# A change to a kernel

A Trainium2 kernel in raw Bass. Each change is traced through the code before it is run; then its result is given, and at the end why.

## The inputs

From the reference program:

~~~python
D_MODEL = 1024
BATCH = 1
SEQ = 512
DEPTH = 2
HEAD_DIM = 64
A_GROUPS = ((128, 1), (512, 4), (2048, 16))
A_HEADS_PER_GROUP = 4
A_N_GROUPS = len(A_GROUPS)
A_WIDTH = A_N_GROUPS * A_HEADS_PER_GROUP * HEAD_DIM
A_OUT = A_HEADS_PER_GROUP * HEAD_DIM
BLK = 128
B_CHUNK = 128
B_GROUPS = 4
B_WIDTH = 512
B_GROUP_DIM = B_WIDTH // B_GROUPS
C_WINDOWS = (2, 4, 8, 16)
C_GROUPS = len(C_WINDOWS)
C_WIDTH = 512
C_GROUP_DIM = C_WIDTH // C_GROUPS
N_BRANCH = 3
D_FF = 2816
EPS = 1e-6
Q_OFF = 0
K_OFF = Q_OFF + A_WIDTH
V_OFF = K_OFF + A_WIDTH
UB_OFF = V_OFF + A_WIDTH
VB_OFF = UB_OFF + B_WIDTH
C_OFF = VB_OFF + B_WIDTH
G_OFF = C_OFF + C_WIDTH
IN_WIDTH = G_OFF + N_BRANCH * D_MODEL
kernel_name = "hybrid_dilated_gmlp_pool_macaron"
_drawn_inputs = setup_inputs
def setup_inputs(seed: int = 0) -> dict:
    key = jax.random.key(seed)
    ks = jax.random.split(key, 32)
    f32 = jnp.float32
    nrm = lambda k, shape, fan_in: jax.random.normal(k, shape, f32) * (fan_in ** -0.5)
    gain = lambda k, shape: 1.0 + 0.05 * jax.random.normal(k, shape, f32)
    small = lambda k, shape: 0.01 * jax.random.normal(k, shape, f32)
    L = DEPTH
    return {
        "x": jax.random.normal(ks[0], (BATCH, SEQ, D_MODEL), f32),
        "ffn1_norm": gain(ks[1], (L, D_MODEL)),
        "ffn1_w_gate": nrm(ks[2], (L, D_MODEL, D_FF), D_MODEL),
        "ffn1_w_up": nrm(ks[3], (L, D_MODEL, D_FF), D_MODEL),
        "ffn1_w_down": nrm(ks[4], (L, D_FF, D_MODEL), D_FF),
        "mix_norm": gain(ks[5], (L, D_MODEL)),
        "w_in": nrm(ks[6], (L, D_MODEL, IN_WIDTH), D_MODEL),
        "b_gate": small(ks[7], (L, N_BRANCH * D_MODEL)),
        "b_ln_g": gain(ks[8], (L, B_WIDTH)),
        "b_ln_b": small(ks[9], (L, B_WIDTH)),
        "b_w_s": nrm(ks[10], (L, B_GROUPS, B_CHUNK, B_CHUNK), B_CHUNK),
        "b_b_s": gain(ks[11], (L, B_GROUPS, B_CHUNK)),
        "c_w": nrm(ks[12], (L, C_GROUPS, C_GROUP_DIM, C_GROUP_DIM), C_GROUP_DIM),
        "c_scale": gain(ks[13], (L, C_GROUPS, C_GROUP_DIM)),
        "w_proj_a": nrm(ks[14], (L, A_OUT, D_MODEL), A_OUT),
        "w_proj_b": nrm(ks[15], (L, B_WIDTH, D_MODEL), B_WIDTH),
        "w_proj_c": nrm(ks[16], (L, C_WIDTH, D_MODEL), C_WIDTH),
        "w_out": nrm(ks[17], (L, D_MODEL, D_MODEL), D_MODEL),
        "ffn2_norm": gain(ks[18], (L, D_MODEL)),
        "ffn2_w_gate": nrm(ks[19], (L, D_MODEL, D_FF), D_MODEL),
        "ffn2_w_up": nrm(ks[20], (L, D_MODEL, D_FF), D_MODEL),
        "ffn2_w_down": nrm(ks[21], (L, D_FF, D_MODEL), D_FF),
        "final_norm": gain(ks[22], (D_MODEL,)),
    }
def setup_inputs(seed=0):
    import zlib
    import numpy as np
    out = dict(_drawn_inputs(seed))
    spreads = {}
    factors = {'b_gate': 8.0,
     'b_ln_g': 4.196,
     'b_ln_b': 31.628,
     'b_b_s': 2.793,
     'c_scale': 2.969,
     'ffn2_norm': 3.483}
    for name, (base, spread) in spreads.items():
        noise = np.random.default_rng([zlib.crc32(name.encode()), seed]).standard_normal(out[name].shape)
        drawn = base * np.exp(spread * noise) if base else spread * noise
        out[name] = __import__('jax').numpy.asarray(drawn.astype(out[name].dtype))
    for name, factor in factors.items():
        out[name] = (out[name] * factor).astype(out[name].dtype)
    return out
~~~

## The kernel

This version passes the check below. Parts that the changes do not touch are left out, as marked.

~~~python
from contextlib import ExitStack, contextmanager
import concourse.bass as bass
from concourse import mybir
F32 = mybir.dt.float32
F32R = mybir.dt.float32r
BF16 = mybir.dt.bfloat16
I32 = mybir.dt.int32
ALU = mybir.AluOpType
ACT = mybir.ActivationFunctionType
P = 128
EPS = 1e-6
HEAD_DIM = 64
HEADS = 4
GROUPS = 3
# ... lines 15 to 20 left out
UNIT_K = 8
UNIT_N = 256
class Count:
    def __init__(self, start=0):
        self.base, self.local, self.outer = start, 0, []
    def next(self, n=1):
        self.local += n
        return self.base + self.local
    def now(self, more=0):
        return self.base + (self.local + more)
    def enter(self, i, per):
        self.outer.append((self.base, self.local))
        self.base, self.local = self.base + self.local + i * per, 0
    def leave(self, rounds, per):
        base, local = self.outer.pop()
        self.base, self.local = base, local + rounds * per
# ... lines 37 to 46 left out
def trunk(nc, x, ffn1_norm, ffn1_w_gate, ffn1_w_up, ffn1_w_down, mix_norm, w_in, b_gate, b_ln_g,
# ... lines 48 to 51 left out
    KD = D // P
# ... lines 53 to 66 left out
    HQ = P // 2
# ... lines 68 to 80 left out
    with ExitStack() as ctx:
# ... lines 82 to 84 left out
        KB_ = 1024
        xT = at("xT", 0, KD * S)
        h_hi = at("h_hi", 16 * KB_, KD * S, F32R)
        h_lo = at("h_lo", 32 * KB_, KD * S, F32R)
        raw = [at(f"raw{s}", (48 + 8 * s) * KB_, UNIT_K * UNIT_N) for s in range(2)]
        w_hi = [at(f"w_hi{s}", (64 + 16 * s) * KB_, UNIT_K * UNIT_N, F32R) for s in range(2)]
        w_lo = [at(f"w_lo{s}", (72 + 16 * s) * KB_, UNIT_K * UNIT_N, F32R) for s in range(2)]
        rstd = at("rstd", 96 * KB_, S)
        acc = at("acc", 98 * KB_, S)
# ... lines 94 to 102 left out
        small = at("small", 117 * KB_ + 512, P)
# ... lines 104 to 168 left out
        assert N_VEC <= P
        psum = [ctx.enter_context(nc.psum_tensor(f"psum{s}", [P, 2 * S], F32)) for s in range(2)]
        side = [ctx.enter_context(nc.psum_tensor(f"side{s}", [P, 2 * S], F32)) for s in range(2)]
        def sem(name):
            return ctx.enter_context(nc.semaphore(name))
# ... lines 174 to 189 left out
        hi_made = sem("hi_made")
        split_made = sem("split_made")
# ... lines 192 to 239 left out
        part_made = sem("part_made")
        product_done = sem("product_done")
# ... lines 242 to 256 stand in the diff
            i = index7(n)
            return ((raw7, raw[1 - s0], raw[s0])[i % 3], (raw7_lo, raw_lo[1 - s0], raw_lo[s0])[i % 3],
                    t7_sum[s0][i % 3], t7_lo[s0][i % 3], (hi7_0, hi7_1[s0])[i % 2])
        def home_d(d, w):
            return w, w_hi[w] if d else hi_d, w_lo[w]
# ... lines 262 to 268 left out
        def _(sp):
            counts = dict(split_made=Count())
            def first_quarters():
                counts["split_made"].next()
                for q in range(D_PAIRS):
                    a = slice(q * 2 * UNIT_N, (q + 1) * 2 * UNIT_N)
                    sp.dma_start(raw[0][:, a].rearrange("p (k n) -> p k n", n=UNIT_N),
# ... lines 276 to 288 left out
            def load(parts):
                slot = load.slot
                sp.wait_ge(split_made, counts["split_made"].next())
                n = sum(src.shape[2] for src in parts)
                dst = raw[slot][:, 0:UNIT_K * n].rearrange("p (k n) -> p k n", n=n)
                for c, src in reversed(list(enumerate(parts))):
                    w = src.shape[2]
                    sp.dma_start(dst[:, 0:src.shape[1], c * w:(c + 1) * w], src).then_inc(raw_loaded[slot], 16)
                load.slot = 1 - slot
            load.slot = 0
# ... lines 299 to 304 left out
            def load_ffn(layer, w_gate, w_up, w_down, opened):
                s0 = 1 - load.slot if opened else load.slot
                g0 = counts["split_made"].now() - opened
                load7.dst = (raw7, raw[1 - s0], raw[s0])
                def split_of(n):
                    sp.wait_ge(split_made, g0 + n + 3)
# ... lines 311 to 317 left out
                for b, (p0, p1) in enumerate(PART_PAIRS):
                    for j in range(2 * (p1 - p0)):
# ... lines 320 to 325 left out
                        else:
                            free7[n][0](free7[n][1])
                            load7(src, index7(n))
                            counts["split_made"].next()
                            load.slot = 1 - load.slot
                    k0, k1 = DOWN_K[b]
                    for d in range(D_PAIRS):
# ... lines 333 to 345 left out
                        load.slot = 1 - load.slot
            load.slot = 1
            for layer in range(DEPTH):
# ... lines 349 to 352 left out
                for u in range(GROUPS):
                    load([view(w_in, layer, V_OFF + u * UNIT_N, UNIT_N)])
                for jp in range(2):
                    for a in QK_UNITS:
                        views = [view(w_in, layer, (Q_OFF if c < GROUPS else K_OFF) + (c % GROUPS) * A_OUT + jp * P, P)
# ... lines 358 to 369 left out
                with rounds(sp, D_PAIRS - 1, counts, split_made=6) as i:
                    load_merge(i * UNIT_N + UNIT_N)
                with rounds(sp, D_PAIRS // 2, counts, split_made=2) as half:
# ... lines 373 to 382 left out
        def _(pool):
# ... lines 384 to 404 left out
            for r in range(RES):
# ... lines 406 to 417 left out
                m1 = masks[:, r * KEYS + NEAR:r * KEYS + NEAR + P]
                nc.gpsimd.affine_select(out=m1, in_=m1, compare_op=ALU.is_ge, fill=MASKED, base=0,
                                        pattern=[[-1, P]], channel_multiplier=1).then_inc(mask_step, 1)
# ... lines 421 to 429 stand in the diff
                                           "vb", "p", "pT", "head", "y", "merged", "unit7", "s", "acc_split")}
            counts["unit"] = Count(2)
# ... lines 432 to 438 left out
            def unit():
                pe.wait_ge(split_made, counts["unit"].next())
                slot = pe_slot[0]
                pe_slot[0] = 1 - slot
                return w_hi[slot], w_lo[slot]
# ... lines 444 to 462 left out
            def one_column(o, w):
                whi, wlo = w
                for k in range(KD):
                    for n, (l, r) in enumerate(((whi, h_hi), (whi, h_lo), (wlo, h_hi))):
# ... lines 467 to 472 left out
            def norm_sums(by_token):
                first = counts["acc"].now() == 0
                pe.wait_ge(acc_ready, counts["acc"].next(1 + KD))
                o = begin_side(0)
                if first:
                    mm = nc.tensor.matmul(o[:, 0:S], ones[:, :], acc[:, :], start=True, stop=True)
# ... lines 479 to 485 left out
            def token_sums(o, at_col):
                for t in range(TILES):
                    mm = nc.tensor.matmul(o[:, at_col + t:at_col + t + 1], acc[:, t * P:(t + 1) * P], ones[:, 0:1],
                                          start=True, stop=True)
                return mm
            def open_ffn():
                o = begin(0)
                columns(o, unit(), h_hi, h_lo, range(KD), True, True, need=need_h).then_inc(unit_done, 1)
# ... lines 494 to 500 left out
            def unit7(n, s0):
                s = n % 2
                o, o2 = begin(s), begin_side(s)
                _, w_lo_, _, t, hi = buffers7(n, s0)
# ... lines 505 to 523 left out
            def ffn():
# ... lines 525 to 528 left out
                for n in range(2, 2 * PART_PAIRS[0][1]):
                    columns(begin(n % 2), unit(), h_hi, h_lo, range(KD), True, True).then_inc(unit_done, 1)
# ... lines 531 to 586 left out
            for layer in range(DEPTH):
                ffn()
                o = begin(0)
                columns(o, unit(), h_hi, h_lo, range(KD), True, True, need=need_h).then_inc(unit_done, 1)
# ... lines 591 to 598 left out
                columns(o, unit(), h_hi, h_lo, range(KD), True, True).then_inc(unit_done, 1)
# ... lines 600 to 607 left out
                for u in range(2):
                    o = begin(u)
                    columns(o, unit(), h_hi, h_lo, range(KD), True, True).then_inc(unit_done, 1)
# ... lines 611 to 641 left out
                for u in range(GROUPS):
                    columns(begin(u % 2), unit(), h_hi, h_lo, range(KD), True, True).then_inc(unit_done, 1)
# ... lines 644 to 649 left out
                for s in (1, 0):
                    columns(begin(s), unit(), h_hi, h_lo, range(KD), True, True).then_inc(unit_done, 1)
# ... lines 652 to 654 left out
                for c in range(2):
                    one_column(o[:, c * S:(c + 1) * S], unit()).then_inc(unit_done, 1)
# ... lines 657 to 710 left out
                def value_pair(n):
# ... lines 712 to 715 left out
                    parts = ((0, 1, P, 0, P), (0, 2, 2 * P, 0, P), (0, 0, 0, 0, HQ), (0, 3, HQ, HQ, P),
                             (1, r, NEAR, 0, P), (2, r, NEAR + P, 0, P))
                    for m, (g, t, c0, q0, q1) in enumerate(parts):
                        for b in range(2):
                            col = t * A_WIDTH + g * A_OUT + (2 * jp + b) * HEAD_DIM
                            mm = nc.tensor.matmul(side[1][rows_of(b), KEYS + q0:KEYS + q1], v[:, col:col + HEAD_DIM],
                                                  pT[b][:, c0:c0 + q1 - q0], start=(m == 0), stop=(m == len(parts) - 1))
                            if m == len(parts) - 1:
# ... lines 724 to 733 left out
                def project(last_head=False):
                    columns(begin(1), unit(), yb_hi, yb_lo, range(KB), True, True).then_inc(unit_done, 1)
                    if last_head:
                        pe.wait_ge(head_made, counts["head"].now(1))
                    columns(begin(0), unit(), ya_hi, ya_lo, range(KA), True, True).then_inc(unit_done, 1)
                    columns(begin(1), unit(), yc_hi, yc_lo, range(KB), True, True).then_inc(unit_done, 1)
                pe.wait_ge(y_ready, counts["y"].next(2))
                project(True)
                with rounds(pe, D_PAIRS - 1, counts, unit=6, ev0=3, ev1=3):
                    for s in (0, 1, 0):
                        columns(begin(s), unit(), h_hi, h_lo, range(KD), True, True).then_inc(unit_done, 1)
# ... lines 745 to 749 left out
                for s in OUT_BANKS:
                    o = begin(s) if s < 2 else begin_side(0)
                    columns(o, unit(), m_hi, m_lo, range(KD), True, True, need=need_merged).then_inc(unit_done, 1)
# ... lines 753 to 765 left out
            pe.wait_ge(acc_ready, counts["acc"].next(1 + KD))
# ... lines 767 to 772 left out
        @block.scalar
        def _(act):
            counts = {k: Count(1) for k in ("ev0", "ev1", "se0", "se1")}
# ... lines 776 to 786 stand in the diff
                    act.wait_ge(evacuated[s], counts[f"ev{s}"].next())
                else:
                    act.wait_ge(side_evacuated[s - 2], counts[f"se{s - 2}"].next())
            norms = [1]
            def input_hi(gain, d):
                for c in range(2):
                    a = bass.ds(d * (2 * S) + c * S, S)
                    mm = nc.scalar.activation(h_hi[:, a], xT[:, a], ACT.Copy,
                                              scale=table[:, bass.ds(gain + 2 * d + c, 1)])
                mm.then_inc(h_hi_made, 1)
            def square(d, sq):
                nc.scalar.activation(sq[:, :], pair(xT, d), ACT.Square).then_inc(sq_made, 1)
            def residual(gain, d, s):
# ... lines 800 to 802 left out
                if d == D_PAIRS - 1:
                    norms[0] += 1
                    act.wait_ge(acc_ready, norms[0] * (1 + KD))
                    nc.scalar.activation(acc_hi[:, :], acc[:, :], ACT.Copy).then_inc(acc_hi_made, 1)
# ... lines 807 to 815 left out
            def root(cols=None):
                counts["sd0"].next()
                act.wait_ge(side_evacuated[0], counts["se0"].next())
# ... lines 819 to 826 stand in the diff
                g0 = counts["unit"].now()
                s0 = 1 - slot[0] if last else slot[0]
                def sums_hi(made, which):
                    act.wait_ge(s_made, counts["s"].now(made))
                    for q in which:
                        a = slice(q * KH * HALF, (q + 1) * KH * HALF)
                        nc.scalar.activation(s_hi[:, a], s_sum[:, a], ACT.Copy).then_inc(s_hi_made, 1)
                def silu():
                    nc.scalar.activation(gs[:, :], gs[:, :], ACT.Silu).then_inc(silu_made, 1)
                def inner(i):
                    first = i == 0
                    if not (first and not last):
                        split()
                    counts["unit"].next()
                    split(UNIT_K if i < PART_PAIRS[0][1] - 1 else DOWN_K[0][1])
                    counts["unit"].next()
# ... lines 843 to 849 left out
                def inner_hi(i):
                    act.wait_ge(act_made, counts["act"].next())
                    nc.scalar.activation(pair(act_hi, i), us[:, :], ACT.Copy).then_inc(act_hi_made, 1)
                def done(n):
                    act.wait_ge(unit_done, g0 + n + 3)
                def hi(dst, src):
                    nc.scalar.activation(dst, src, ACT.Copy).then_inc(hi_made, 1)
                def hi_b1(n):
# ... lines 858 to 860 left out
                    hi(w[:, B11_:B11_ + 2 * Q].rearrange("p (h k n) -> p h k n", h=2, n=P), blocks(w_raw)[:, :, :, 0, :])
                def hi_t123(n):
                    w_raw, w_lo_, t, t_lo, w = buffers7(n, s0)
                    act.wait_ge(t_made, counts["t"].next())
                    hi(w[:, 0:3 * Q], t[:, 0:3 * Q])
                def hi_rest(n):
                    w_raw, w_lo_, t, t_lo, w = buffers7(n, s0)
                    act.wait_ge(t_made, counts["t"].next())
                    hi(w[:, T4_:T4_ + Q], t[:, T4_:T4_ + Q])
                    hi(tile7(w, B22_), blocks(w_raw)[:, 1, :, 1, :])
                def up_hi(i):
# ... lines 872 to 874 left out
                    nc.scalar.activation(pair(act_hi, i), us[:, :], ACT.Copy).then_inc(act_hi_made, 1)
                def split_d(k, d):
                    r, w, _ = home_d(d, slot[0])
                    slot[0] = 1 - slot[0]
                    if d == 1:
                        act.wait_ge(loaded7[0], counts["l0"].next(16))
                    else:
                        act.wait_ge(raw_loaded[r], counts[f"raw{r}"].next(16))
                    act.wait_ge(unit_done, counts["unit"].now(2))
                    a = slice(0, k * UNIT_N)
                    hi(w[:, a], (raw7 if d == 1 else raw[r])[:, a])
# ... lines 886 to 888 left out
                for b, (p0, p1) in enumerate(PART_PAIRS):
                    n0, k = PART_AT[b], 2 * (p1 - p0)
                    if b > 0:
                        for n in range(n0, n0 + k):
# ... lines 893 to 905 left out
                            nc.scalar.activation(p1_copy, side[n % 2][:, S:S + HALF], ACT.Copy).then_inc(p1_copied, 1)
# ... lines 907 to 920 left out
                    for d in range(D_PAIRS):
                        end = d == D_PAIRS - 1
                        if not end:
                            split_d(k, d + 1) if b > 0 else split(k)
# ... lines 925 to 930 left out
                        elif not last or layer < DEPTH - 1:
                            split()
                        counts["unit"].next()
# ... lines 934 to 940 left out
                if last:
                    if layer < DEPTH - 1:
                        split()
# ... lines 944 to 947 left out
            nc.scalar.activation(ones_r[:, :], ones[:, :], ACT.Copy)
            act.wait_ge(vectors_turned, 1)
            nc.scalar.activation(table[:, 0:GAINS], psum[0][:, 0:GAINS], ACT.Copy).then_inc(table_made, 1)
            act.wait_ge(table_made, 1)
            X_IN = (side[0], side[1], psum[1], side[0])
            def first_input(d, c):
                if c == 0:
                    act.wait_ge(turned, d + 1)
                nc.scalar.activation(h_hi[:, (2 * d + c) * S:(2 * d + c + 1) * S], X_IN[d][:, c * S:(c + 1) * S], ACT.Copy,
                                     scale=table[:, T_FFN1 + 2 * d + c:T_FFN1 + 2 * d + c + 1]).then_inc(first_h_hi, 1)
            def first_weights(q):
                a = slice(q * 2 * UNIT_N, (q + 1) * 2 * UNIT_N)
                act.wait_ge(first_loaded[q], 16)
                nc.scalar.activation(w_hi[0][:, a], raw[0][:, a], ACT.Copy).then_inc(first_hi, 1)
            def keep(d, taken_):
                act.wait_ge(first_h, 2 * d + 2)
                nc.scalar.activation(pair(xT, d), X_IN[d][:, :], ACT.Copy).then_inc(taken_, 1)
# ... lines 965 to 976 left out
            slot[0] = 1
            split()
# ... lines 979 to 985 left out
            nc.scalar.activation(table[:, GAINS:N_VEC], side[1][:, GAINS:N_VEC], ACT.Copy).then_inc(side_evacuated[1], 1)
            act.wait_ge(side_evacuated[1], counts["se1"].next())
            for layer in range(DEPTH):
# ... lines 989 to 991 left out
                act.dma_start(cw[:, :].rearrange("p (g s) -> p g s", s=P),
                              c_w[bass.ds(layer, 1)].rearrange("a g t s -> t (a g) s")).then_inc(params_loaded, 16)
# ... lines 994 to 1005 stand in the diff
                    if s == 0:
                        counts["se0"].next()
                    for c in range(2):
                        g = 2 * s + c
                        mm = nc.scalar.activation(yc_hi[:, g * S:(g + 1) * S], side[s][:, c * S:(c + 1) * S], ACT.Copy,
# ... lines 1011 to 1023 stand in the diff
                                                  psum[u][:, t * UNIT_N:(t + 1) * UNIT_N], ACT.Gelu,
                                                  scale=norm_cols[:, t:t + 1])
                    mm.then_inc(evacuated[u], 1)
                    counts[f"ev{u}"].next()
                def gating_hi(s):
                    act.wait_ge(yb_made, counts["yb"].next())
                    nc.scalar.activation(pair(yb_hi, s), gs[:, :], ACT.Copy).then_inc(yb_hi_made, 1)
                act.wait_ge(ln_var_made, counts["ln"].next())
                nc.scalar.activation(ln_rs, ln_rs, ACT.Sqrt).then_inc(ln_std_made, 1)
                def take_values(u):
                    s = V_SIDES[u]
                    act.wait_ge(side_done[s], counts[f"sd{s}"].next())
                    nc.scalar.activation(
                        v[:, :].rearrange("p (r n) -> p r n", r=RES)[:, :, u * UNIT_N:(u + 1) * UNIT_N],
                        side[s][:, :].rearrange("p (r n) -> p r n", r=RES), ACT.Copy).then_inc(side_evacuated[s], 1)
# ... lines 1039 to 1045 stand in the diff
                counts["se0"].next()
                gating_hi(0)
                step(parts=2)
# ... lines 1049 to 1051 left out
                step(n=P)
                counts["ev0"].next()
                take_values(2)
                step(n=P)
                step(parts=2)
# ... lines 1057 to 1060 left out
                def head_hi(n):
# ... lines 1062 to 1064 left out
                    nc.scalar.activation(dst, side[1][:, KEYS:KEYS + P], ACT.Copy).then_inc(ya_hi_made, 1)
# ... lines 1066 to 1075 left out
                def take_turned():
                    act.wait_ge(pT_written, counts["pT_written"].next())
                    nc.scalar.activation(pT[0][:, :], side[1][:, 0:KEYS], ACT.Copy).then_inc(pT_made, 1)
                    act.wait_ge(pT_written, counts["pT_written"].next())
                    nc.scalar.activation(pT[1][:, :], side[0][:, 0:KEYS], ACT.Copy).then_inc(side_evacuated[0], 1)
# ... lines 1081 to 1083 left out
                for n in range(PAIRS):
                    if n == 0:
                        step(parts=2)
                    if n > 0:
                        head_hi(n - 1)
                    if n == 1:
                        step(parts=2)
                    if n == 5:
                        step()
                    for b in range(2):
                        exponential(b)
                    if n in (2, 3):
                        step()
                    if n == 6:
                        step(KB)
# ... lines 1099 to 1104 left out
                def project(d, col):
                    step(KA)
                    sigmoids(2, 0, col)
                    step(KB)
                    step()
# ... lines 1110 to 1112 left out
                    nc.scalar.activation(pair(m_hi, d), gate[0][:, :], ACT.Copy).then_inc(merged_hi_made, 1)
                project(0, bias_col)
                with rounds(act, D_PAIRS - 1, counts, unit=6, raw0=48, raw1=48, ev0=3, ev1=3, merged=1) as i:
                    col = bias_col + i * 2 + 2
                    for g in range(3):
                        step(KB if g == 2 else UNIT_K)
# ... lines 1119 to 1121 left out
                for d, s in enumerate(OUT_BANKS):
                    step()
# ... lines 1124 to 1128 left out
            for n, (t, c0, c1) in enumerate(OUT_ACT):
                act.wait_ge(turned, D_PAIRS + t + 1)
                nc.scalar.activation(x_out[:, t * D + c0:t * D + c1], (side + psum)[t][:, c0:c1], ACT.Copy,
                                     scale=norm_cols[:, t:t + 1]).then_inc(out_made[1], 1)
                act.wait_ge(out_made[1], n + 1)
# ... lines 1134 to 1140 stand in the diff
            counts |= {k: Count(1) for k in ("ev0", "ev1", "se0", "se1")}
            slot = [0]
            def side_out(s, ins):
                ins.then_inc(side_evacuated[s], 1)
                return counts[f"se{s}"].next()
            def chain(ins):
                ins.then_inc(dve_step, 1)
                dve.wait_ge(dve_step, counts["step"].next())
            def split(k=UNIT_K, n=UNIT_N):
                s = slot[0]
                slot[0] = 1 - s
                dve.wait_ge(hi_made, counts["hi"].next())
# ... lines 1153 to 1158 stand in the diff
            def done():
                dve.wait_ge(unit_done, counts["unit"].next() + 2)
            def evac(s, ins):
                ins.then_inc(evacuated[s], 1)
                return counts[f"ev{s}"].next()
            rstd2 = rstd[:, :].unsqueeze(1).broadcast_to([P, 2, S])
# ... lines 1165 to 1168 left out
            def residual(scale, gain, d, s):
                take(scale, d, s)
                add_squares(us)
                input_lo(gain, d)
                if d == D_PAIRS - 1:
                    dve.wait_ge(acc_hi_made, counts["acc_hi"].next())
                    nc.vector.tensor_tensor(acc_lo[:, :], acc[:, :], acc_hi[:, :].bitcast(F32), ALU.subtract).then_inc(acc_split, 1)
            def last_residual(scale, d, s):
                if d == D_PAIRS - 1:
                    for c in range(2):
# ... lines 1179 to 1183 left out
                        i_ = nc.vector.scalar_tensor_tensor(x_, src, scale, x_, ALU.mult, ALU.add)
# ... lines 1185 to 1187 left out
                    for c in range(2):
                        dve.wait_ge(sq_made, counts["sq"].next())
                        dve.wait_ge(acc_ready, counts["acc"].now())
                        nc.vector.tensor_tensor(acc[:, :], acc[:, :], us[:, c * S:(c + 1) * S], ALU.add).then_inc(acc_ready, 1)
                        counts["acc"].next()
                else:
                    take(scale, d, s)
# ... lines 1195 to 1199 left out
            def take(scale, d, s):
                x_, src = pair(xT, d), (psum + side)[s][:, :]
                if scale is None:
                    i_ = nc.vector.tensor_copy(x_, src)
                else:
                    i_ = nc.vector.scalar_tensor_tensor(x_, src, scale, x_, ALU.mult, ALU.add)
# ... lines 1206 to 1211 left out
            def input_lo(gain, d):
                dve.wait_ge(h_hi_made, counts["h_hi"].next())
                for c in range(2):
                    a = bass.ds(d * (2 * S) + c * S, S)
                    i_ = nc.vector.scalar_tensor_tensor(h_lo[:, a], xT[:, a], table[:, bass.ds(gain + 2 * d + c, 1)],
                                                        h_hi[:, a].bitcast(F32), ALU.mult, ALU.subtract)
                i_.then_inc(h_ready, 1)
            def add_squares(sq):
                dve.wait_ge(sq_made, counts["sq"].next())
                for c in range(2):
                    dve.wait_ge(acc_ready, counts["acc"].now())
                    nc.vector.tensor_tensor(acc[:, :], acc[:, :], sq[:, c * S:(c + 1) * S], ALU.add).then_inc(acc_ready, 1)
                    counts["acc"].next()
            def clear_acc():
                nc.vector.memset(acc[:, :], 0.0).then_inc(acc_ready, 1)
                counts["acc"].next()
            def inverse_root(by_token):
                dve.wait_ge(side_done[0], counts["side0"].next())
                if by_token:
                    nc.vector.tensor_scalar(norm_cols, side[0][:, S:S + TILES], 1.0 / D, EPS, ALU.mult, ALU.add)
                side_out(0, nc.vector.tensor_scalar(rstd[:, :], side[0][:, 0:S], 1.0 / D, EPS, ALU.mult, ALU.add))
                dve.wait_ge(std_made, counts["std"].next())
                if by_token:
                    nc.vector.reciprocal(norm_cols, norm_cols)
                nc.vector.reciprocal(rstd[:, :], rstd[:, :]).then_inc(rstd_made, 1)
                dve.wait_ge(rstd_made, counts["rstd"].next())
            def ffn(layer, own, gain, last):
# ... lines 1239 to 1262 left out
                def while_up(i):
                    if i == 1:
                        normalise_input(range(KH))
                    elif i == 2:
                        sums_a()
                        nc.vector.memset(small[:, 126:127], 0.0).then_inc(s_made, 1)
# ... lines 1269 to 1307 left out
                def lo_first(n):
                    w_raw, w_lo_, t, t_lo, w = buffers7(n, s0)
                    dve.wait_ge(hi_made, counts["hi"].next())
                    nc.vector.tensor_tensor(blocks(w_lo_)[:, :, :, 0, :], blocks(w_raw)[:, :, :, 0, :], w[:, B11_:B11_ + 2 * Q].bitcast(F32)
                                            .rearrange("p (h k n) -> p h k n", h=2, n=P), ALU.subtract).then_inc(part_made, 1)
                    dve.wait_ge(hi_made, counts["hi"].next())
                    nc.vector.tensor_tensor(t_lo[:, 0:3 * Q], t[:, 0:3 * Q], w[:, 0:3 * Q].bitcast(F32),
                                            ALU.subtract).then_inc(part_made, 1)
                def lo_rest(n):
                    w_raw, w_lo_, t, t_lo, w = buffers7(n, s0)
                    dve.wait_ge(hi_made, counts["hi"].next())
                    nc.vector.tensor_tensor(t_lo[:, T4_:T4_ + Q], t[:, T4_:T4_ + Q], w[:, T4_:T4_ + Q].bitcast(F32),
                                            ALU.subtract).then_inc(part_made, 1)
                    dve.wait_ge(hi_made, counts["hi"].next())
                    nc.vector.tensor_tensor(blocks(w_lo_)[:, 1, :, 1, :], blocks(w_raw)[:, 1, :, 1, :], tile7(w, B22_).bitcast(F32), ALU.subtract).then_inc(split_made, 1)
                def split_d(k, d):
                    r, w, lo = home_d(d, slot[0])
                    slot[0] = 1 - slot[0]
                    dve.wait_ge(hi_made, counts["hi"].next())
                    a = slice(0, k * UNIT_N)
                    nc.vector.tensor_tensor(lo[:, a], (raw7 if d == 1 else raw[r])[:, a], w[:, a].bitcast(F32),
                                            ALU.subtract).then_inc(split_made, 1)
# ... lines 1330 to 1403 left out
                if last:
                    if layer < DEPTH - 1:
                        split()
            handed = 100
            for s_, n in ((evacuated[0], 1), (evacuated[1], 1), (side_evacuated[0], 1), (side_evacuated[1], 1),
                          (split_made, 2), (unit_done, 2), (head_made, 1)):
                for _ in range(n):
                    nc.vector.memset(small[:, handed:handed + 1], 0.0).then_inc(s_, 1)
# ... lines 1412 to 1415 left out
            def first_input(k):
# ... lines 1417 to 1419 left out
                nc.vector.scalar_tensor_tensor(h_lo[:, a], X_IN[d][:, c * S:(c + 1) * S], table[:, T_FFN1 + k:T_FFN1 + k + 1],
                                               h_hi[:, a].bitcast(F32), ALU.mult, ALU.subtract).then_inc(first_h, 1)
            def first_weights(q):
                a = slice(q * 2 * UNIT_N, (q + 1) * 2 * UNIT_N)
                dve.wait_ge(first_hi, q + 1)
                nc.vector.tensor_tensor(w_lo[0][:, a], raw[0][:, a], w_hi[0][:, a].bitcast(F32),
                                        ALU.subtract).then_inc(first_split if q < D_PAIRS - 1 else split_made, 1)
# ... lines 1427 to 1442 left out
            slot[0] = 1
            split()
            total = squares[0]
            dve.wait_ge(sq_made, counts["sq"].next(2))
            for d in range(1, D_PAIRS):
                if d > 1:
                    dve.wait_ge(sq_made, counts["sq"].next())
                chain(nc.vector.tensor_tensor(total[:, :], total[:, :], squares[d][:, :], ALU.add))
            nc.vector.tensor_tensor(acc[:, :], total[:, 0:S], total[:, S:2 * S],
                                    ALU.add).then_inc(acc_ready, 1 + KD)
            counts["acc"].next(1 + KD)
            for layer in range(DEPTH):
                ffn(layer, layer * KD + T_FFN1, layer * KD + T_MIX, False)
                def pool_sums(g):
# ... lines 1457 to 1459 left out
                    while shift < w:
                        nxt = sums[b]
                        chain(nc.vector.tensor_tensor(nxt[:, PAD:CP], cur[:, PAD:CP], cur[:, PAD - shift:CP - shift], ALU.add))
# ... lines 1463 to 1469 left out
                def yc_lo_part(s):
# ... lines 1471 to 1474 left out
                                                            table[:, bass.ds(T_CSCALE + layer * KB + g, 1)],
                                                            yc_hi[:, g * S:(g + 1) * S].bitcast(F32), ALU.mult, ALU.subtract)
# ... lines 1477 to 1483 stand in the diff
                        for s in range(2):
                            nc.vector.memset(sums[s][:, 0:PAD], 0.0)
                    done()
                    c2 = c_pad[:, 2 * u * CP:2 * (u + 1) * CP].rearrange("p (c s) -> p c s", s=CP)[:, :, PAD:CP]
# ... lines 1488 to 1498 stand in the diff
                        counts["side1"].next()
                        counts["se1"].next()
# ... lines 1501 to 1507 stand in the diff
                    dve.wait_ge(evacuated[u], counts[f"ev{u}"].now())
                for t in range(TILES):
                    i_ = nc.vector.bn_stats(ln_stats[:, 6 * t:6 * t + 6], vb[:, t * BW:(t + 1) * BW])
                chain(i_)
                nc.vector.memset(small[:, 126:127], 0.0)
# ... lines 1513 to 1516 left out
                nc.vector.tensor_scalar(ln_rs, var, EPS, None, ALU.add).then_inc(ln_var_made, 1)
                dve.wait_ge(ln_std_made, counts["ln_std"].next())
                chain(nc.vector.reciprocal(ln_rs, ln_rs))
                for t in range(TILES):
# ... lines 1521 to 1527 stand in the diff
                nc.vector.tensor_tensor(vb4, vb4, ln_b[:, :].unsqueeze(1).broadcast_to([P, TILES, BW]),
                                        ALU.add).then_inc(vb_ready, 1)
                def gating(s):
# ... lines 1531 to 1534 left out
                    v_ = side_out(s, nc.vector.tensor_tensor(
                        g4, side[s][:, :].rearrange("p (g b t) -> p g b t", g=2, t=CHUNK),
                        bias_s[:, 2 * s * CHUNK:2 * (s + 1) * CHUNK].rearrange("p (g t) -> p g t", t=CHUNK)
                        .unsqueeze(2).broadcast_to([P, 2, TILES, CHUNK]), ALU.add))
# ... lines 1539 to 1544 left out
                rstd_i = rstd[:, :].rearrange("p (i r) -> p i r", r=RES)
                def take_values(u):
# ... lines 1547 to 1550 left out
                        i_ = nc.vector.tensor_tensor(
                            vT[u][:, c * S:(c + 1) * S].rearrange("p (r i) -> p i r", r=RES),
                            psum[u % 2][:, c * S:(c + 1) * S].rearrange("p (i r) -> p i r", r=RES), rstd_i, ALU.mult)
# ... lines 1554 to 1560 stand in the diff
                        counts["se0"].next(2)
                        counts["side1"].next()
                        counts["se1"].next()
                    done()
                    take_values(u)
                def take_qk(jp, chunk, s, c):
                    if chunk == GROUPS:
                        return nc.vector.tensor_tensor(qk[jp][:, chunk * S:(chunk + 1) * S], psum[s][:, c * S:(c + 1) * S],
                                                       rstd[:, :], ALU.mult)
                    d_ = qk[jp][:, chunk * S:(chunk + 1) * S].rearrange("p (r i) -> p i r", r=RES)
                    s_ = psum[s][:, c * S:(c + 1) * S].rearrange("p (i r) -> p i r", r=RES)
                    return nc.vector.scalar_tensor_tensor(d_, s_, HEAD_DIM ** -0.5 if chunk < GROUPS else 1.0, rstd_i,
                                                          ALU.mult, ALU.mult)
                step()
# ... lines 1575 to 1577 left out
                step(n=P)
                take_qk(0, 2, 0, 0)
                evac(0, take_qk(0, 3, 0, 1))
                step(n=P)
                take_qk(0, 4, 1, 0)
                step()
# ... lines 1584 to 1592 left out
                def masked_max(n, b, scored):
                    r = n % RES
                    return nc.vector.tensor_tensor_reduce(
                        p_tile[b][:, :], scored[:, 0:KEYS], masks[:, r * KEYS:(r + 1) * KEYS],
                        1.0, 3 * MASKED, ALU.add, ALU.max, row_max[:, b:b + 1])
# ... lines 1598 to 1600 left out
                def score_max(n):
                    dve.wait_ge(side_done[0], counts["side0"].next())
                    nc.vector.memset(small[:, 126:127], 0.0)
# ... lines 1604 to 1608 left out
                    nc.vector.memset(small[:, 126:127], 0.0)
# ... lines 1610 to 1620 left out
                def take_half(h):
# ... lines 1622 to 1628 left out
                    else:
                        evac(0, nc.vector.tensor_tensor(gate[m - 3][:, c * S:(c + 1) * S], psum[0][:, c * S:(c + 1) * S],
                                                        rstd[:, :], ALU.mult))
# ... lines 1632 to 1652 left out
                def project(d):
# ... lines 1654 to 1665 left out
                    nc.vector.tensor_tensor(gate[0][:, :], gate[0][:, :], gate[2][:, :], ALU.add).then_inc(merged_made, 1)
# ... lines 1667 to 1684 left out
            dve.wait_ge(std_made, counts["std"].next())
            nc.vector.reciprocal(norm_cols[:, 0:TILES], norm_cols[:, 0:TILES]).then_inc(rstd_made, 1)
            dve.wait_ge(rstd_made, counts["rstd"].next())
# ... lines 1688 to 1710 left out
~~~

## The check

Each version is built for the chip and then run in the instruction-level simulator with its race detector on. The run must end, and the outputs must be finite and agree with the reference within bounds. A version can fail by a data race, a semaphore race, a deadlock, NaN or inf, wrong values, a read of memory that it has not written, or a refusal by the build. The simulator fills memory that was never written with NaN and refuses most reads of bytes that still belong to an earlier tile.

## Change 1, to the kernel above

~~~diff
--- before.py
+++ after.py
@@ -242,15 +242,21 @@
         s_made = sem("s_made")
         s_hi_made = sem("s_hi_made")
         s_ready = sem("s_ready")
+        negative_made = sem("negative_made")
+        lo_added = [sem(f"lo_added{s}") for s in range(2)]
         block = ctx.enter_context(nc.Block())
         PHASE = 6 * 2 * 3 * KD
         SCORES_AT = (10, 48, 86, 124, 162, 194, 226, 258)
         TURNS_AT = (38, 76, 114, 152, 185, 217, 249, 281)
+        ADDED = 8
+        ADDED_SLOT = (1, 1)
         MASK_STEPS = 1 + P // RES + (RES - 1) + 6 * RES
         OUT_DVE = ((0, 0, D // 2), (0, D // 2, D), (2, 0, D), (3, 0, D // 2))
         OUT_ACT = ((1, 0, D // 2), (1, D // 2, D), (3, D // 2, D))
         SUMS_AT = D - P
         OUT_BANKS = (0, 2, 0, 1)
+        def first_slot(layer):
+            return ADDED_SLOT[layer]
         def index7(n):
             return n - PART_AT[1 if n < PART_AT[2] else 2]
         def buffers7(n, s0):
@@ -421,9 +427,17 @@
                 n += 1
             assert n == MASK_STEPS
             for layer in range(DEPTH):
+                def low_parts(i):
+                    j = layer * ADDED + i
+                    s = (first_slot(layer) + i) % 2
+                    pool.wait_ge(negative_made, j + 1)
+                    pool.dma_start(w_lo[s][:, :].bitcast(F32), raw[s][:, :], accum_op=ALU.add).then_inc(lo_added[s], 16)
+                low_parts(0)
                 pool.wait_ge(side_evacuated[1], 4 + layer * 4 + (2 * layer + 1) * (PART_PAIRS[2][1] - PART_PAIRS[1][0]))
                 nc.gpsimd.affine_select(out=w_sT[:, :], in_=w_sT[:, :], compare_op=ALU.is_ge, fill=0.0, base=0,
                                         pattern=[[0, KB], [1, CHUNK]], channel_multiplier=-1).then_inc(w_sT_made, 1)
+                for i in range(1, ADDED):
+                    low_parts(i)
         @block.tensor
         def _(pe):
             counts = {k: Count() for k in ("ev0", "ev1", "sv0", "sv1", "h", "acc", "act", "w_sT", "pooled",
@@ -776,11 +790,13 @@
             counts |= {k: Count() for k in ("unit", "raw0", "raw1", "act", "sd0", "sd1", "ln", "yb", "neg",
                                             "pT_written", "head", "merged", "unit7", "l0", "l1", "l2", "t", "s")}
             slot = [0]
-            def split(k=UNIT_K, n=UNIT_N, parts=1):
+            def split(k=UNIT_K, n=UNIT_N, parts=1, added=False):
                 s = slot[0]
                 slot[0] = 1 - s
                 act.wait_ge(raw_loaded[s], counts[f"raw{s}"].next(16 * parts))
                 act.wait_ge(unit_done, counts["unit"].now(2))
+                if added:
+                    nc.scalar.activation(w_lo[s][:, :], raw[s][:, :], ACT.Copy, scale=-1.0).then_inc(negative_made, 1)
                 nc.scalar.activation(w_hi[s][:, 0:k * n], raw[s][:, 0:k * n], ACT.Copy).then_inc(hi_made, 1)
             def taken(s):
                 if s < 2:
@@ -819,8 +835,8 @@
                 if cols is not None:
                     nc.scalar.activation(cols, cols, ACT.Sqrt)
                 nc.scalar.activation(rstd[:, :], rstd[:, :], ACT.Sqrt).then_inc(std_made, 1)
-            def step(k=UNIT_K, n=UNIT_N, parts=1):
-                split(k, n, parts)
+            def step(k=UNIT_K, n=UNIT_N, parts=1, added=False):
+                split(k, n, parts, added)
                 counts["unit"].next()
             widths = [k1 - k0 for k0, k1 in DOWN_K]
             def ffn(layer, gain, last):
@@ -994,12 +1010,13 @@
                 act.dma_start(bias_s[:, :], b_b_s[bass.ds(layer, 1)].rearrange("a g s -> (a g s)").partition_broadcast(P)).then_inc(params_loaded, 16)
                 act.dma_start(ln_g[:, :], b_ln_g[bass.ds(layer, 1)].rearrange("a s -> (a s)").partition_broadcast(P)).then_inc(params_loaded, 16)
                 act.dma_start(ln_b[:, :], b_ln_b[bass.ds(layer, 1)].rearrange("a s -> (a s)").partition_broadcast(P)).then_inc(params_loaded, 16)
-                step()
+                assert slot[0] == ADDED_SLOT[layer]
+                step(added=True)
                 root(norm_cols)
                 counts["ev0"].next()
                 act.wait_ge(side_done[1], counts["sd1"].next())
                 nc.scalar.activation(w_sT[:, :], side[1][:, 0:KB * P], ACT.Copy).then_inc(side_evacuated[1], 1)
-                step()
+                step(added=True)
                 counts["ev1"].next()
                 def pool_hi(s):
                     act.wait_ge(side_done[s], counts[f"sd{s}"].next())
@@ -1011,13 +1028,13 @@
                                                   scale=table[:, bass.ds(T_CSCALE + layer * KB + g, 1)])
                     mm.then_inc(yc_hi_made, 1)
                 for u in range(2):
-                    step()
+                    step(added=True)
                     act.wait_ge(evacuated[u], counts[f"ev{u}"].next())
                     nc.scalar.activation(pair(ub, u), pair(ub, u), ACT.Gelu).then_inc(gelu_made, 1)
                     pool_hi(u)
                 act.wait_ge(rstd_made, 2 + layer * 3)
                 for u in range(2):
-                    step()
+                    step(added=True)
                     act.wait_ge(unit_done, counts["unit"].now(2))
                     for t in range(TILES):
                         mm = nc.scalar.activation(vb[:, t * BW + u * UNIT_N:t * BW + (u + 1) * UNIT_N],
@@ -1039,7 +1056,7 @@
                     if s == 0:
                         counts["se0"].next()
                 for u in range(GROUPS):
-                    step(parts=1 if u < GROUPS - 1 else 2)
+                    step(parts=1 if u < GROUPS - 1 else 2, added=u < GROUPS - 1)
                     counts[f"ev{u % 2}"].next()
                 take_values(0)
                 counts["sd0"].next()
@@ -1134,7 +1151,7 @@
                 act.dma_start(out[0, t * P:(t + 1) * P, c0:c1], x_out[:, t * D + c0:t * D + c1]).then_inc(stored, 16)
         @block.vector
         def _(dve):
-            counts = {k: Count() for k in ("unit", "hi", "step", "h_hi", "sq", "acc", "side0", "side1", "std", "rstd",
+            counts = {k: Count() for k in ("unit", "hi", "mark", "added0", "added1", "step", "h_hi", "sq", "acc", "side0", "side1", "std", "rstd",
                                            "silu", "act_hi", "gelu", "ln_std", "yc_hi", "yb_hi", "exp",
                                            "head", "gate", "merged", "pooled", "y", "half", "scored_b", "unit7",
                                            "l0", "l1", "l2", "s_hi", "t", "acc_hi")}
@@ -1153,6 +1170,13 @@
                 a = slice(0, k * n)
                 nc.vector.tensor_tensor(w_lo[s][:, a], raw[s][:, a], w_hi[s][:, a].bitcast(F32),
                                         ALU.subtract).then_inc(split_made, 1)
+            def split_added():
+                s = slot[0]
+                slot[0] = 1 - s
+                dve.wait_ge(hi_made, counts["hi"].next())
+                dve.wait_ge(lo_added[s], counts[f"added{s}"].next(16))
+                mark = 109 + counts["mark"].next()
+                nc.vector.memset(small[:, mark:mark + 1], 0.0).then_inc(split_made, 1)
             def step(k=UNIT_K, n=UNIT_N):
                 split(k, n)
                 done()
@@ -1477,7 +1501,7 @@
                     side_out(s, i_)
                 for u in range(2):
                     if u == 0:
-                        split()
+                        split_added()
                         inverse_root(True)
                         for i in range(4):
                             nc.vector.memset(c_pad[:, i * CP:i * CP + PAD], 0.0)
@@ -1488,11 +1512,11 @@
                     v_ = evac(u, scaled(c2, u))
                     dve.wait_ge(evacuated[u], v_)
                     pool_sums(2 * u)
-                    split()
+                    split_added()
                     pool_sums(2 * u + 1)
                 for u in range(2):
                     if u == 1:
-                        split()
+                        split_added()
                     done()
                     evac(u, scaled(two(pair(ub, u)), u))
                     if u == 1:
@@ -1501,7 +1525,7 @@
                     yc_lo_part(u)
                     counts[f"side{u}"].next()
                 for u in range(2):
-                    split()
+                    split_added()
                     counts["unit"].next()
                     counts[f"ev{u}"].next()
                 for u in range(2):
@@ -1521,7 +1545,7 @@
                     i_ = nc.vector.tensor_scalar(vb[:, t * BW:(t + 1) * BW], vb[:, t * BW:(t + 1) * BW],
                                                  ln_mv[:, 2 * t:2 * t + 1], ln_rs[:, t:t + 1], ALU.subtract, ALU.mult)
                 chain(i_)
-                split()
+                split_added()
                 vb4 = vb[:, :].rearrange("p (t c) -> p t c", c=BW)
                 dve.wait_ge(params_loaded, 16 * 5 + layer * (16 * 5))
                 chain(nc.vector.tensor_tensor(vb4, vb4, ln_g[:, :].unsqueeze(1).broadcast_to([P, TILES, BW]), ALU.mult))
@@ -1554,7 +1578,7 @@
                     evac(u % 2, i_)
                 for u in range(GROUPS):
                     if u > 0:
-                        split()
+                        split_added() if u == 1 else split()
                     if u == 2:
                         gating(0)
                         counts["side0"].next(2)
~~~

### Trace

1. Hunks in order.
 - Semaphores `negative_made`, `lo_added[0..1]`; constants `ADDED = 8`, `ADDED_SLOT = (1, 1)`; helper `first_slot`.
 - Pool: per layer, `low_parts(0)` before the `w_sT` select and `low_parts(1..7)` after it. Each is an accumulating DMA from `raw[s]` into `w_lo[s]`.
 - ACT `split(..., added)`: an extra copy of `raw[s]` times -1.0 into `w_lo[s]`, incrementing `negative_made`. `step` passes the flag on.
 - ACT mixer: an assert on `slot[0]`, and `added=True` on eight steps.
 - DVE: counts `mark`, `added0`, `added1`; `split_added`, which replaces the subtract by a one-column memset in `small`.
 - DVE mixer: eight `split()` calls become `split_added()`.

2. Do the three engines agree on eight units? ACT: one step before `root`, one after the `w_sT` copy, two in the first `for u in range(2)`, two in the second, and u = 0, 1 of `GROUPS`: 1+1+2+2+2 = 8. DVE: u == 0 gives 1, after `pool_sums(2 * u)` gives 2 more (3), u == 1 in the second loop (4), the third loop 2 (6), after the LayerNorm `chain(i_)` (7), `u == 1` in `GROUPS` (8). Pool: i = 0..7. With the unit opened during the FFN there are 9, which equals six 256-wide units of `B_WIDTH`, `B_WIDTH`, `C_WIDTH` plus the three V units. The next unit is ACT's `parts=2` step, which keeps the plain split, as DVE's u == 2 does. The counts agree.

3. Is a full-width access right for all eight? Each added step uses the defaults k = 8, n = 256, so 2048 columns, the whole of `raw[s]` and `w_lo[s]`. None of the narrow `n=P` or two-part units is marked, so no unwritten tail is read.

4. Arithmetic. `w_lo` is F32R, so the ACT copy stores minus the rounded value, the same rounding as `w_hi` with the sign turned if rounding is symmetric. The DMA adds `raw` in fp32: raw - hi, the old value before its own F32R rounding. The remainder of a value after rounding has only the short low bits, so losing the second rounding should cost nothing that the check sees.

5. DMA legality. Accumulation needs the Pool queue, as the Trainium skill's DMA page states, and `pool.dma_start` is that queue. Destination `w_lo[s][:, :].bitcast(F32)` and source `raw[s]` are both F32, so no cast is asked for. Each destination element is named once. The 128 partitions of 2048 contiguous words stay inside the tensors. PSUM is not touched.

6. The same page warns that an accumulate reads its destination and writes later, so nothing may touch those bytes meanwhile. Trip j = 0, slot 1: ACT writes -hi, completes, `negative_made` = 1; Pool waits for 1 and issues. ACT's next instruction writes `w_hi[1]`, other bytes (80 KB against 88 KB). DVE waits `hi_made`, then `lo_added[1]` >= 16, the full count, then the memset increments `split_made`, on which PE's `unit()` waits. Every consumer of `w_lo[1]` is behind the full count.

7. Can SP overwrite `raw[1]` while the DMA still reads it? `load` waits on `split_made`, and that increment now follows both `hi_made` (ACT's reads of `raw` done) and `lo_added` (the DMA done). Closed by `dve.wait_ge(lo_added[s], ...)`.

8. Can ACT's earlier write of `w_lo[s]` hit a matmul still reading the previous unit there? The new activation stands after `act.wait_ge(unit_done, counts["unit"].now(2))`, the wait that already protects `w_hi[s]`, read by the same matmuls of the unit two before. For j = 0 that is the last FFN down unit; PE completes matmuls in order, so older reads are also done. DVE's older `w_lo` writes came before those matmuls through `split_made`.

9. Shared semaphore: trips i and i+2 both use `lo_added[s]`. Trip i+2 needs `negative_made` of a step that waits for `raw_loaded[s]`, whose load waits for `split_made`, which waits for trip i's 16. So never two in flight on one semaphore. Layer 0 ends with 64 on each; layer 1 starts at j = 8 and waits for `negative_made` >= 9, DVE for 80. ACT alone raises `negative_made`.

10. Deadlock? Pool holds `low_parts(1)` behind the `side_evacuated[1]` wait. That is met by ACT's `w_sT` copy, after `root`. `root` needs DVE's `inverse_root`, which is behind the first `split_added`, which needs `lo_added[1]`. Pool issues `low_parts(0)` before the select, so the chain moves. ACT's second added step follows the `w_sT` copy, so Pool is free by then. A middle trip, i = 4: Pool waits only on ACT; ACT's step waits on loads and PE two units back, and ahead of it ACT passes `rstd_made` and `evacuated[1]`, which DVE raises behind older trips; PE's `unit()` waits on older `split_made`. No cycle. In layer 1 `low_parts(0)` delays the select only until step 9, which ACT runs before its `w_sT` copy anyway.

11. Slots. Pool uses (1 + i) % 2: 1, 0, 1, 0, ...; ACT starts at `slot[0]`, asserted equal to 1. The FFN lines that set the parity are partly left out, so 1 in both layers cannot be derived; a mismatch would stop the build at the assert rather than corrupt data.

12. `small` columns. `mark` runs 110 to 125 over 16 trips; `handed` takes 1+1+1+1+2+2+1 = 9 columns, 100 to 108; 126 is the other scratch column. 128 columns exist, so the access is in bounds. Whether a left-out view uses 110 to 125 is not shown.

13. F32R producers. Matmuls now read `w_lo` last written through an F32 bitcast by a DMA instead of by an instruction with F32R output. A builder check on rounded operands could object; the existing `ones_r` copy hints at care there. The Trainium skill does not say that such a check exists.

14. Weighing. The riskiest new access is the accumulating DMA on `w_lo[s]`: `pool.wait_ge(negative_made, j + 1)` closes it before and `dve.wait_ge(lo_added[s], ...)` after. No printed line yields a race, a hang or wrong numbers. The remaining risk is a refusal by the build, through the slot assert or the F32 bitcast. The forecast is a pass.

Verdict before the run: it passes the check (chance of passing: 73 in 100).

### Result

The version passed the check. It also gave the right result on a Trainium2 chip.

## Why change 1 passed

A near version failed with a semaphore race:

~~~text
SemaphoreRace: Pool (I-850) increments semaphore 185:lo_added from 32 to 48 and is not ordered after DVE (I-16902)'s wait for it >= 32, which can be met by Pool (I-848) (incremented it to 32) and also by this update: on hardware the wait may pass after either.
~~~

From that version to this one:

~~~diff
--- before.py
+++ after.py
@@ -244,5 +244,5 @@
         s_ready = sem("s_ready")
         negative_made = sem("negative_made")
-        lo_added = sem("lo_added")
+        lo_added = [sem(f"lo_added{s}") for s in range(2)]
         block = ctx.enter_context(nc.Block())
         PHASE = 6 * 2 * 3 * KD
@@ -432,5 +432,5 @@
                     s = (first_slot(layer) + i) % 2
                     pool.wait_ge(negative_made, j + 1)
-                    pool.dma_start(w_lo[s][:, :].bitcast(F32), raw[s][:, :], accum_op=ALU.add).then_inc(lo_added, 16)
+                    pool.dma_start(w_lo[s][:, :].bitcast(F32), raw[s][:, :], accum_op=ALU.add).then_inc(lo_added[s], 16)
                 low_parts(0)
                 pool.wait_ge(side_evacuated[1], 4 + layer * 4 + (2 * layer + 1) * (PART_PAIRS[2][1] - PART_PAIRS[1][0]))
@@ -1152,5 +1152,5 @@
         @block.vector
         def _(dve):
-            counts = {k: Count() for k in ("unit", "hi", "added", "step", "h_hi", "sq", "acc", "side0", "side1", "std", "rstd",
+            counts = {k: Count() for k in ("unit", "hi", "mark", "added0", "added1", "step", "h_hi", "sq", "acc", "side0", "side1", "std", "rstd",
                                            "silu", "act_hi", "gelu", "ln_std", "yc_hi", "yb_hi", "exp",
                                            "head", "gate", "merged", "pooled", "y", "half", "scored_b", "unit7",
@@ -1172,8 +1172,10 @@
                                         ALU.subtract).then_inc(split_made, 1)
             def split_added():
-                slot[0] = 1 - slot[0]
+                s = slot[0]
+                slot[0] = 1 - s
                 dve.wait_ge(hi_made, counts["hi"].next())
-                dve.wait_ge(lo_added, 16 * counts["added"].next())
-                nc.vector.memset(small[:, 125:126], 0.0).then_inc(split_made, 1)
+                dve.wait_ge(lo_added[s], counts[f"added{s}"].next(16))
+                mark = 109 + counts["mark"].next()
+                nc.vector.memset(small[:, mark:mark + 1], 0.0).then_inc(split_made, 1)
             def step(k=UNIT_K, n=UNIT_N):
                 split(k, n)
~~~

The weak place is the completion count of the accumulating DMAs. Two may be in flight at once: Pool's next one waits only for `negative_made`, which ACT raises without waiting for DVE's wait for the DMA before it. With the single `lo_added` of the near version, DVE's wait for 32 stood beside Pool I-848 (to 32) and I-850 (to 48), nothing ordering the later update after that wait or after the update to 32; the message says either may satisfy it. The DMA page states the same rule: two DMAs in flight on one semaphore let a wait pass before the earlier has fully landed, so each in-flight slot needs its own.

This version keeps `lo_added = [sem(f"lo_added{s}") for s in range(2)]`, increments `lo_added[s]`, and waits with `dve.wait_ge(lo_added[s], counts[f"added{s}"].next(16))`. Consecutive units alternate slots, so the next DMA on one semaphore is two units later. It needs ACT's step on that slot, hence `raw_loaded[s]`, hence SP's load behind `split_made`, which DVE raises only after its wait for the previous 16. That orders each increment after the wait before it.

The memset column also became a fresh `mark` per unit; the message does not concern it. The simulator run and the chip run both passed.

The trace in hindsight. Step 9 decided it: per-slot semaphores and the chain from `split_made` through the load back to the next DMA. Step 2 holds: each step splits the unit ahead, so the first of the nine units is split at the end of `ffn` by the plain `split()`, and the eight added steps are the second to the ninth. The V units are loaded in one part each, so the `parts=2` step at u == 2 is already the first query and key unit. Steps 8 and 11 lean on left-out FFN lines, and 12 on unseen uses of `small`. The pass settles the slot assert of step 11 and the F32 bitcast doubt of step 13.

To carry over. When work on alternating buffers moves to DMAs that can overlap, give each slot its own completion semaphore, and trace that the next DMA on it is issued only after the consumer's wait for the previous full count, or after the increments which that wait counts.
